# A change to a kernel

A Trainium2 kernel in raw Bass. Each change is traced through the code before it is run; then its result is given, and at the end why.

## The inputs

From the reference program:

~~~python
D_MODEL = 1024
BATCH = 1
SEQ = 512
DEPTH = 2
N_MIXERS = 2
N_HEADS = 8
QK_NOPE_DIM = 128
QK_ROPE_DIM = 64
V_HEAD_DIM = 128
Q_LORA_RANK = 512
KV_LORA_RANK = 256
ROPE_THETA = 10000.0
Q_BLOCK = 128
POOL_WINDOWS = (2, 4, 8, 16)
N_POOL_GROUPS = len(POOL_WINDOWS)
POOL_GROUP_DIM = D_MODEL // N_POOL_GROUPS
D_FF_DENSE = 2688
N_EXPERTS = 8
TOP_K = 2
D_FF_EXPERT = 1344
MOE_BLOCK = 256
RMS_EPS = 1e-6
N_MLA_LAYERS = (DEPTH + 1) // 2
N_POOL_LAYERS = DEPTH // 2
kernel_name = "hybrid_mla_pool_moe_decoder"
_drawn_inputs = setup_inputs
def setup_inputs(seed: int = 0) -> dict:
    key = jax.random.key(seed)
    ks = iter(jax.random.split(key, 32))
    def w(shape, fan_in):
        return jax.random.normal(next(ks), shape, jnp.float32) * (fan_in ** -0.5)
    def gain(shape):
        return 1.0 + 0.05 * jax.random.normal(next(ks), shape, jnp.float32)
    LA, LB = N_MLA_LAYERS, N_POOL_LAYERS
    x = jax.random.normal(next(ks), (BATCH, SEQ, D_MODEL), jnp.float32)
    positions = (jnp.arange(SEQ, dtype=jnp.int32)[None, :]
                 + jax.random.randint(next(ks), (BATCH, 1), 0, 1024, dtype=jnp.int32))
    return {
        "x": x,
        "positions": positions,
        "attn_norm": gain((DEPTH, D_MODEL)),
        "ffn_norm": gain((DEPTH, D_MODEL)),
        "mla_w_down": w((LA, D_MODEL, Q_LORA_RANK + KV_LORA_RANK + QK_ROPE_DIM), D_MODEL),
        "mla_q_norm": gain((LA, Q_LORA_RANK)),
        "mla_w_uq": w((LA, Q_LORA_RANK, N_HEADS * (QK_NOPE_DIM + QK_ROPE_DIM)), Q_LORA_RANK),
        "mla_kv_norm": gain((LA, KV_LORA_RANK)),
        "mla_w_ukv": w((LA, KV_LORA_RANK, N_HEADS * (QK_NOPE_DIM + V_HEAD_DIM)), KV_LORA_RANK),
        "mla_w_o": w((LA, N_HEADS * V_HEAD_DIM, D_MODEL), N_HEADS * V_HEAD_DIM),
        "pool_w": w((LB, N_POOL_GROUPS, POOL_GROUP_DIM, POOL_GROUP_DIM), POOL_GROUP_DIM),
        "pool_scale": gain((LB, D_MODEL)),
        "ffn_w_gate": w((LA, D_MODEL, D_FF_DENSE), D_MODEL),
        "ffn_w_up": w((LA, D_MODEL, D_FF_DENSE), D_MODEL),
        "ffn_w_down": w((LA, D_FF_DENSE, D_MODEL), D_FF_DENSE),
        "moe_router": w((LB, D_MODEL, N_EXPERTS), D_MODEL),
        "moe_w_gate": w((LB, N_EXPERTS, D_MODEL, D_FF_EXPERT), D_MODEL),
        "moe_w_up": w((LB, N_EXPERTS, D_MODEL, D_FF_EXPERT), D_MODEL),
        "moe_w_down": w((LB, N_EXPERTS, D_FF_EXPERT, D_MODEL), D_FF_EXPERT),
        "final_norm": gain((D_MODEL,)),
    }
def setup_inputs(seed=0):
    import zlib
    import numpy as np
    out = dict(_drawn_inputs(seed))
    spreads = {}
    factors = {'mla_q_norm': 2.741}
    for name, (base, spread) in spreads.items():
        noise = np.random.default_rng([zlib.crc32(name.encode()), seed]).standard_normal(out[name].shape)
        drawn = base * np.exp(spread * noise) if base else spread * noise
        out[name] = __import__('jax').numpy.asarray(drawn.astype(out[name].dtype))
    for name, factor in factors.items():
        out[name] = (out[name] * factor).astype(out[name].dtype)
    return out
~~~

## The kernel

This version passes the check below. Parts that the changes do not touch are left out, as marked.

~~~python
from contextlib import ExitStack
import concourse.bass as bass
import numpy as np
from concourse import mybir
F32 = mybir.dt.float32
F32R = mybir.dt.float32r
BF16 = mybir.dt.bfloat16
I32 = mybir.dt.int32
ACT = mybir.ActivationFunctionType
ALU = mybir.AluOpType
AX = mybir.AxisListType
P = 128
D = 1024
S = 512
T = S // P
KD = D // P
H = 8
NOPE = 128
ROPE = 64
# ... lines 20 to 25 left out
FG = 3
# ... lines 27 to 29 left out
FEF = FE // P
FTAIL = FE - FEF * P
WINDOWS = (2, 4, 8, 16)
WMAX = max(WINDOWS)
GD = D // len(WINDOWS)
EPS = 1e-6
SCALE = (NOPE + ROPE) ** -0.5
# ... lines 37 to 46 left out
ROUND = 1.5 * 2.0 ** 23
TWO_PI = (6.28125, 0.00193500518798828125, 2 * np.pi - 6.28125 - 0.00193500518798828125)
PI_IN = 3.1415925
UNIT = 1024
SLOTS = 8
STAGES = 8
STAGES_OWN = 6
class plan_weights:
    def __init__(self):
        self.at = {}
        flat = []
        def add(name, slots, stages, twice=()):
# ... lines 59 to 74 left out
        last, uses, seen = {}, [0] * STAGES, {}
# ... lines 76 to 101 left out
def trunk(nc, a, out):
    plan = plan_weights()
    with ExitStack() as ctx:
        def sb(name, shape, dt=F32):
            return ctx.enter_context(nc.sbuf_tensor(name, shape, dt))
        def sem(name):
            return ctx.enter_context(nc.semaphore(name))
        bank = [ctx.enter_context(nc.psum_tensor(f"bank{b}", [P, 512], F32)) for b in range(8)]
        w_hi = sb("w_hi", [P, SLOTS, UNIT], F32R)
        w_lo = sb("w_lo", [P, SLOTS, UNIT], F32R)
# ... lines 112 to 120 left out
        ident = sb("ident", [P, P])
# ... lines 122 to 126 left out
        band = sb("band", [P, 4, P + WMAX])
        band0 = sb("band0", [P, 4, WMAX])
        krT = sb("krT", [P, S])
        qr_now = sb("qr_now", [P, S])
        router = sb("router", [P, KD, E])
# ... lines 132 to 143 left out
        posi = sb("posi", [P, T], I32)
# ... lines 145 to 148 left out
        cqT_hi, cqT_lo = (m[:, 0:4 * S].rearrange("p (k s) -> p k s", k=4) for m in (act_hi_mem, act_lo_mem))
        ckvT_hi, ckvT_lo = (m[:, 4 * S:6 * S].rearrange("p (k s) -> p k s", k=2) for m in (act_hi_mem, act_lo_mem))
        f_hi, f_lo = (m[:, 0:FG * S].rearrange("p (k s) -> p k s", k=FG) for m in (act_hi_mem, act_lo_mem))
        def view(at, n, k=None):
            v = scratch[:, at:at + n]
            return v if k is None else v.rearrange("p (k n) -> p k n", k=k)
        xn = view(0, T * D, T)
# ... lines 156 to 158 left out
        freq = view(5120, ROPE // 2)
        posf = view(5152, T)
        angle, turns, folded, over = (view(5184 + P * n, P, T) for n in range(4))
        trig_arg = view(7808, 384).rearrange("p (a t n) -> p a t n", a=3, t=T)
        gain = view(8192, D)
        qn = view(0, 1024, 2)
# ... lines 165 to 170 stand in the diff
        f_silu = view(4096, 1024, 2)
        f_act = view(5120, 1024, 2)
        xnT = [view(4096 + 1024 * n, 1024, 8) for n in range(2)]
        pscale = view(6144, 1024)
# ... lines 175 to 178 left out
        band_first = view(7168, 4 * (P + WMAX), 4)
# ... lines 180 to 182 left out
        yT = view(6144, KD * C, KD)
        xT = view(6144 + KD * C, KD * C, KD)
# ... lines 185 to 187 left out
        y_in = view(0, 8 * D, 8)
        def stage(s):
            return stage_own[:, s, :] if s < STAGES_OWN else stage_more[:, s - STAGES_OWN, :]
        xbuf = nc.dram_tensor("xbuf", (XROWS, D), F32, kind="Internal").ap()
# ... lines 192 to 197 stand in the diff
        pos_landed = sem("pos_landed")
        router_landed = sem("router_landed")
        pscale_landed = sem("pscale_landed")
# ... lines 201 to 219 left out
        xn_ready = sem("xn_ready")
        dve_step = sem("dve_step")
        trig_ready = sem("trig_ready")
# ... lines 223 to 230 left out
        cT_lo = sem("cT_lo")
# ... lines 232 to 234 left out
        ropeT_done = sem("ropeT_done")
        qr_ready = sem("qr_ready")
# ... lines 237 to 263 left out
        z_done = sem("z_done")
# ... lines 265 to 286 left out
        gains = {"attn0": a["attn_norm"][0:1], "ffn0": a["ffn_norm"][0:1], "attn1": a["attn_norm"][1:2],
# ... lines 288 to 296 left out
        def _(sp):
            def load(name, j, pieces, i=0, job=0):
                back = plan.back(name, j)
                if name in ("step", "tail"):
                    sp.wait_ge(expert_used, plan.unit(name, j, i, job) - (back - 1) + (AHEAD - plan.split))
                elif name == "pre":
                    sp.wait_ge(weight_lo, plan.split)
                elif back is not None:
                    sp.wait_ge(weight_lo, plan.unit(name, j, i, job) - (back - 1))
                s = plan.stage(name, j)
                for dst, src in pieces(stage(s)):
                    sp.dma_start(dst, src).then_inc(landed[s], 16)
            def cols(st, k, n):
                return st[:, 0:k * n].rearrange("p (k n) -> p k n", k=k)
            def x_in(t):
                sp.dma_start(h[:, t, :], a["x"][0, t * P:(t + 1) * P, :]).then_inc(x_landed[t], 16)
# ... lines 313 to 318 stand in the diff
            for k in range(4, 6):
                rows("down", k)
            x_in(2)
# ... lines 322 to 324 left out
            for j in range(2):
                load("rope", j, lambda st: [(st[:, m * 512:m * 512 + 512].rearrange("p (h n) -> p h n", h=H),
                                             w_uq[:, 2 * j + m, :].rearrange("p (h n) -> p h n", h=H)[:, :, NOPE:])
                                            for m in range(2)])
            with sp.Fori(0, H // 2) as pair:
# ... lines 330 to 334 left out
            with sp.Fori(0, FI) as i:
# ... lines 336 to 347 left out
            sp.wait_ge(routed, 1)
            jobs = sp.value_load(table[0:1, 0:1], min_val=E, max_val=JMAX)
            with sp.Fori(0, jobs) as job:
                e = sp.value_load(table[0:1, bass.ds(job + 1, 1)], min_val=0, max_val=E - 1)
                e_next = sp.value_load(table[0:1, bass.ds(job + 2, 1)], min_val=0, max_val=E - 1)
# ... lines 353 to 356 left out
                with sp.Fori(0, (FEF - 2) // 2) as i:
# ... lines 358 to 365 left out
                sp.wait_ge(scattered, 16 * 2 * T)
                sp.wait_ge(xT_done, 1)
# ... lines 368 to 371 left out
            sp.wait_ge(out_stored, 16 * T)
        @block.gpsimd
        def _(pool):
            steps = [0]
            def link(ins):
                steps[0] += 1
                ins.then_inc(pool_step, 1)
                pool.wait_ge(pool_step, steps[0])
            g = nc.gpsimd
            g.memset(eps_t[:, :], EPS).then_inc(eps_ready, 1)
            g.memset(ident[:, :], 0.0)
            link(g.memset(ident_b[:, :], 0.0))
            for m in (ident, ident_b):
# ... lines 385 to 391 stand in the diff
            link(g.memset(before_b[:, :], 1.0))
            g.affine_select(out=causal[:, :], in_=causal[:, :], compare_op=ALU.is_ge, fill=NEG, base=0,
                            pattern=[[-1, P]], channel_multiplier=1)
            g.affine_select(out=before_b[:, :], in_=before_b[:, :], compare_op=ALU.is_ge, fill=0.0, base=-1,
                            pattern=[[1, P]], channel_multiplier=-1).then_inc(consts_ready, 1)
            pool.dma_start(gain_c[:, 0:QR], a["mla_q_norm"].partition_broadcast(P).rearrange("p o d -> p (o d)")
                           ).then_inc(gainc_landed, 16)
            pool.dma_start(gain_c[:, QR:], a["mla_kv_norm"].partition_broadcast(P).rearrange("p o d -> p (o d)")
# ... lines 400 to 406 left out
            for n, w in enumerate(WINDOWS):
                g.memset(band[:, n, :], 1.0 / w)
                g.iota(band0[:, n, :], [[1, WMAX]], base=1, channel_multiplier=0, allow_small_or_imprecise_dtypes=True
# ... lines 410 to 415 left out
            for n, w in enumerate(WINDOWS):
                for m, width in ((band, P + WMAX), (band0, WMAX)):
# ... lines 418 to 421 left out
                link(g.tensor_tensor(band[:, n, 0:P], band[:, n, 0:P], ident[:, :], ALU.subtract))
                link(g.tensor_tensor(band0[:, n, :], band0[:, n, :], ident[:, 0:WMAX], ALU.subtract))
            pool.sem_inc(consts_ready, 1)
            pool.wait_ge(down_freed, KD)
            half = (JMAX + 2) // 2 * C
            for rows in (xbuf[0:half, :], xbuf[half:, :], ybuf[E * C:, :]):
                pool.dma_start(rows.rearrange("(p r) (c n) -> p (r c) n", p=ZP, n=P),
                               zeros[0:ZP, :].unsqueeze(1).broadcast_to([ZP, rows.shape[0] // ZP * (D // P), P])
                               ).then_inc(zero_stored, 16)
            pool.wait_ge(pv_done, H)
            pool.wait_ge(pT_dve, H)
            pool.wait_ge(xn_ready, T)
            g.iota(iota_c, [[1, C]], base=0, channel_multiplier=0, allow_small_or_imprecise_dtypes=True
                   ).then_inc(iotas_ready, 1)
            link(g.tensor_copy(band_first, band[:, :, :]))
            g.tensor_copy(band_first[:, :, 0:WMAX], band0[:, :, :]).then_inc(consts_ready, 1)
            pool.dma_start(gain, gains["ffn0"].partition_broadcast(P).rearrange("p o d -> p (o d)")).then_inc(gain_landed, 16)
            pool.wait_ge(xn_ready, 2 * T)
            pool.dma_start(gain, gains["attn1"].partition_broadcast(P).rearrange("p o d -> p (o d)")).then_inc(gain_landed, 16)
            pool.dma_start(pscale, a["pool_scale"].partition_broadcast(P).rearrange("p o d -> p (o d)")
                           ).then_inc(pscale_landed, 16)
            pool.wait_ge(xn_ready, 3 * T)
            pool.dma_start(gain, gains["ffn1"].partition_broadcast(P).rearrange("p o d -> p (o d)")).then_inc(gain_landed, 16)
            pool.wait_ge(routed, 1)
            pool.wait_ge(zero_stored, 48)
            for c in range(2 * T):
                pool.indirect_dma_start(out=xbuf, out_offset=bass.IndirectOffsetOnAxis(ap=dest[:, c:c + 1], axis=0),
                                        in_=xn[:, c % T, :], in_offset=None).then_inc(scattered, 16)
# ... lines 450 to 470 left out
        def _(act):
            s = nc.scalar
            steps = [0]
            def link(ins):
                steps[0] += 1
                ins.then_inc(act_step, 1)
                act.wait_ge(act_step, steps[0])
            def split(name, j, i=0, job=0, n=UNIT, parts=P):
                st, sl = plan.stage(name, j), plan.slot(name, j)
                act.wait_ge(landed[st], plan.landed(name, j, i, job))
                s.copy(w_hi[0:parts, sl, 0:n], stage(st)[0:parts, 0:n]).then_inc(weight_hi, 1)
            def norm_std(q, t):
                link(s.activation(xn[:, t, :], h[:, t, :], ACT.Square, scale=D ** -0.5, accum_out=sumsq[:, q:q + 1]))
# ... lines 484 to 490 left out
            act.dma_start(posi[:, :], a["positions"].rearrange("o (t p) -> p (o t)", p=P),
                          allow_slow_non_contiguous=True).then_inc(pos_landed, 16)
            act.dma_start(freq, a["rope_freq"].partition_broadcast(P).rearrange("p o d -> p (o d)")
                          ).then_inc(freq_landed, 16)
# ... lines 495 to 499 left out
            def c_std_of(t):
                if t < T - 1:
                    act.wait_ge(c_done, t + 1)
                else:
                    act.wait_ge(down_freed, KD)
                b = 4 + 2 * (t % 2)
                s.activation(cn[:, t % 2, 0:QR], bank[b][:, :], ACT.Square, scale=QR ** -0.5, accum_out=sumsq[:, 16 + t:17 + t])
                link(s.activation(cn[:, t % 2, QR:QR + KVR], bank[b + 1][:, 0:KVR], ACT.Square, scale=KVR ** -0.5,
                                  accum_out=sumsq[:, 20 + t:21 + t]))
                s.activation(rms[:, 16 + t:17 + t], sumsq[:, 16 + t:17 + t], ACT.Sqrt, bias=eps_t[:, 0:1])
                s.activation(rms[:, 20 + t:21 + t], sumsq[:, 20 + t:21 + t], ACT.Sqrt, bias=eps_t[:, 0:1]).then_inc(c_std, 1)
            def c_hi(t):
                act.wait_ge(cT_done, t + 1)
                tok = slice(t * P, (t + 1) * P)
                s.copy(cqT_hi[:, :, tok], bank[2][:, :].rearrange("p (k n) -> p k n", k=4))
                s.copy(ckvT_hi[:, :, tok], bank[3][:, 0:2 * P].rearrange("p (k n) -> p k n", k=2)).then_inc(cT_hi, 1)
# ... lines 516 to 523 left out
            x_std(2)
            x_std(3)
            act.wait_ge(trig_ready, 1)
            s.activation(sin_t[:, :, 32:64], trig_arg[:, 0], ACT.Sin)
# ... lines 528 to 535 stand in the diff
            c_hi(1)
            c_std_of(2)
            for j in range(4):
                act.wait_ge(down_freed, j + 1)
# ... lines 540 to 546 stand in the diff
                s.mul(qn[:, hd, :], bank[4][:, :], SCALE).then_inc(q_ready, 1)
            c_hi(2)
            c_std_of(3)
# ... lines 550 to 557 stand in the diff
            q_out(0, 1)
            act.wait_ge(k_done, 2)
            for j in range(2):
                split("pair", j, 1)
            def attention(pair, more, between):
# ... lines 563 to 574 left out
                def head_out(hd):
                    act.wait_ge(pv_done, pair * 2 + hd + 1)
                    s.copy(oT_hi[:, bass.ds(pair * 2 + hd, 1), :], bank[3][:, :].unsqueeze(1)).then_inc(o_hi, 1)
# ... lines 578 to 584 left out
                if more:
                    s.copy(qr_now[:, :].unsqueeze(1), qrT[:, bass.ds(pair + 1, 1), :])
# ... lines 587 to 599 left out
            with act.Fori(0, H // 2 - 2) as pair:
                attention(pair, True, next_pair(pair))
            attention(H // 2 - 2, True, lambda place: [split("wo", k) for k in ((0,), (1, 2), (3,), (4, 5))[place]])
            act.wait_ge(k_done, H)
            attention(H // 2 - 1, False, lambda place: [split("wo", k) for k in ((6,), (7,), (), ())[place]])
# ... lines 605 to 642 left out
            for d in range(KD):
                act.wait_ge(z_done, d + 1)
# ... lines 645 to 683 left out
            act.dma_start(gain, gains["final"].partition_broadcast(P).rearrange("p o d -> p (o d)")).then_inc(final_landed, 16)
# ... lines 685 to 696 left out
        def _(pe):
            t_ = nc.tensor
            def mm3(dst, st_hi, st_lo, mv_hi, mv_lo, start, stop, check=False):
                t_.matmul(dst, st_lo, mv_hi, start=start, stop=False, skip_group_check=check)
                t_.matmul(dst, st_hi, mv_lo, start=False, stop=False, skip_group_check=check)
                return t_.matmul(dst, st_hi, mv_hi, start=False, stop=stop, skip_group_check=check)
# ... lines 703 to 705 left out
            def transposes(src, banks):
                for k in range(8):
                    last = t_.transpose(bank[banks[k // 4]][:, k % 4 * P:k % 4 * P + P], src[:, k * P:(k + 1) * P], ident[:, :])
                return last
            def norm_T(q, t, banks=(0, 1)):
                pe.wait_ge(xn_ready, q + 1)
# ... lines 712 to 714 left out
                transposes(xn[:, t, :], banks).then_inc(xnT_done, 1)
            def tok(t):
                return slice(t * P, (t + 1) * P)
            def down(t, between=None):
# ... lines 719 to 722 left out
                def part(k, half):
                    lo, hi = ((0, QR), (QR, DOWN))[half]
                    sl = weights("down", k)
                    return mm3(bank[b + half][:, 0:hi - lo], hnT_hi[:, k, tok(t)], hnT_lo[:, k, tok(t)],
                               w_hi[:, sl, lo:hi], w_lo[:, sl, lo:hi], k == 0, k == KD - 1)
                for k in range(KD):
                    if k == 6 and between:
                        between()
                    for half in range(2):
                        last = part(k, half)
# ... lines 733 to 736 left out
            def latents_T(t):
                pe.wait_ge(c_ready, t + 1)
                if t:
                    pe.wait_ge(cT_lo, t)
                for k in range(7):
                    last = t_.transpose(bank[2 + k // 4][:, k % 4 * P:k % 4 * P + P], cn[:, t % 2, k * P:(k + 1) * P],
                                        ident[:, :])
# ... lines 744 to 747 left out
            down(1, lambda: norm_T(2, 2))
            norm_T(3, 3)
            latents_T(0)
# ... lines 751 to 770 stand in the diff
                return m[:, k, hd, :]
            def wkv(part, k):
                m = (w_hi, w_lo)[part][:, plan.slot("pair", 1), :].rearrange("p (k h n) -> p k h n", k=2, h=2)
                return m[:, k]
            def q_head(pair, hd, first=False):
                if not first:
                    pe.wait_ge(q_ready, 2 * pair + hd)
                weights("pair", 0, pair)
                for k in range(4):
                    last = mm3(bank[4][:, :], wq(0, k, hd), wq(1, k, hd), cqT_hi[:, k, :], cqT_lo[:, k, :], k == 0, k == 3)
                last.then_inc(q_done, 1)
            def k_head(pair, hd, first=False):
# ... lines 783 to 785 left out
                for k in range(2):
                    last = mm3(bank[5][:, :], wkv(0, k)[:, hd, 0:NOPE], wkv(1, k)[:, hd, 0:NOPE],
                               ckvT_hi[:, k, :], ckvT_lo[:, k, :], k == 0, k == 1)
                last.then_inc(k_done, 1)
            def values(pair, first=False):
# ... lines 791 to 793 left out
                for t in range(T):
                    for k in range(2):
                        last = mm3(bank[6 + t // 2][:, t % 2 * 256:t % 2 * 256 + 256].rearrange("p (h n) -> p h n", h=2),
                                   ckvT_hi[:, k, tok(t)], ckvT_lo[:, k, tok(t)], wkv(0, k)[:, :, NOPE:], wkv(1, k)[:, :, NOPE:],
                                   k == 0, k == 1)
                last.then_inc(v_done, 1)
# ... lines 800 to 817 stand in the diff
                def scores(hd):
                    if hd == 0:
                        pe.wait_ge(q_ready, pair * 2 + 2)
                        pe.wait_ge(k_ready, pair * 2 + 2)
                    r = slice(ROPE * hd, ROPE * hd + ROPE)
                    for qb in range(T):
# ... lines 824 to 826 left out
                        t_.matmul(dst[:, 0:n], qn[:, hd, tok(qb)], kn[:, hd, 0:n], start=True, stop=False)
                        t_.matmul(dst[:, 0:n], qr_now[r, tok(qb)], krT[r, 0:n], start=False, stop=False)
                        t_.matmul(dst[:, tok(qb)], ident_b[:, :], causal[:, :], start=False, stop=True
                                  ).then_inc(scores_done, 1)
                def turn(hd):
                    for qb in range(T):
                        pe.wait_ge(probs_ready, pair * 8 + 4 * hd + qb + 1)
                        at = qb * (qb + 1) // 2 * P
                        for kb in range(qb + 1):
                            col = (qb - kb) * P + (256 if kb == 3 else 0)
                            last = t_.transpose(bank[min(kb, 2)][:, col:col + P],
                                                probs[:, hd, at + kb * P:at + kb * P + P], ident[:, :])
                    last.then_inc(pT_done, 1)
                def head_out(hd):
# ... lines 841 to 843 left out
                    for kb, at in enumerate((0, 512, 896, 1152)):
                        last = t_.matmul(bank[3][:, kb * P:S], v_nat[:, kb, hd * VD:(hd + 1) * VD],
# ... lines 846 to 853 left out
            def next_pair(pair):
                def filler(place):
                    if place == 0:
                        q_head(pair + 1, 0)
                    elif place == 1:
                        k_head(pair + 1, 0)
                    elif place == 2:
                        values(pair + 1)
                        q_head(pair + 1, 1)
# ... lines 863 to 865 left out
            with pe.Fori(0, H // 2 - 1) as pair:
                attention(pair, next_pair(pair))
            def wo_part(t, k):
                sl = weights("wo", k)
                for half in range(2):
                    at = slice(512 * half, 512 * half + 512)
                    last = mm3(bank[4 + 2 * (t % 2) + half][:, :], oT_hi[:, k, tok(t)], oT_lo[:, k, tok(t)],
# ... lines 873 to 877 left out
            def first_heads(place):
                if place == 2:
                    pe.wait_ge(v_ready, H)
# ... lines 881 to 894 left out
            for k in range(H):
# ... lines 896 to 898 left out
            def gate_or_up(i, j, q):
                sl = weights("ffn", 2 * j + q, i)
                for k in range(KD):
                    last = mm3(bank[2 * (j % 2) + q][:, :], w_hi[:, sl, k * P:(k + 1) * P], w_lo[:, sl, k * P:(k + 1) * P],
                               hnT_hi[:, k, :], hnT_lo[:, k, :], k == 0, k == KD - 1)
                return last
            def first_tile():
                for lo, hi in ((0, S - P), (S - P, S)):
                    if lo:
                        pe.wait_ge(xnT_lo, 2 * T)
                    for q in range(2):
                        sl = weights("ffn", q)
# ... lines 911 to 915 left out
                        for k in range(KD):
                            last = mm3(bank[q][:, lo:hi], w_hi[:, sl, k * P:(k + 1) * P], w_lo[:, sl, k * P:(k + 1) * P],
                                       hnT_hi[:, k, lo:hi], hnT_lo[:, k, lo:hi], k == 0 and lo == 0, k == KD - 1 and hi == S,
                                       check=True)
                return last
            def ffn(i, first=False):
# ... lines 922 to 930 left out
                sl = [weights("ffn", 2 * FG + j, i) for j in range(FG)]
                pe.wait_ge(act_lo, i * FG + 2)
                for half in range(2):
                    at = slice(512 * half, 512 * half + 512)
                    for j in range(FG):
                        if j == 2 and half == 0:
                            pe.wait_ge(act_lo, i * FG + 3)
                        for t in range(T):
# ... lines 939 to 942 left out
                            last = mm3(bank[4 + t][:, :], f_hi[:, j, tok(t)], f_lo[:, j, tok(t)],
                                       w_hi[:, sl[j], at], w_lo[:, sl[j], at], j == 0, j == FG - 1)
                            if j == FG - 1:
                                last.then_inc(ffn_done, 1)
            ffn(0, first=True)
# ... lines 948 to 962 stand in the diff
                    sl = weights("pool", g // 2)
                    for k in range(2):
                        at = ((g % 2) * 2 + k) * GD
                        last = mm3(bank[mix_bank[t] + g // 2][:, g % 2 * GD:g % 2 * GD + GD],
                                   zT_hi[:, 2 * g + k, tok(t)], zT_lo[:, 2 * g + k, tok(t)],
                                   w_hi[:, sl, at:at + GD], w_lo[:, sl, at:at + GD], k == 0, k == 1)
                if groups[-1] == 3:
                    last.then_inc(mix_done, 1)
            def rows_T(t):
                pe.wait_ge(xn_ready, 3 * T + t + 1)
                pe.wait_ge(xnT_hi, 2 * T + t)
                pe.wait_ge(xnT_lo, 2 * T + t)
                transposes(xn[:, t, :], (6, 7)).then_inc(xnT_done, 1)
            def logits(t):
                pe.wait_ge(xnT_hi, 2 * T + t + 1)
                pe.wait_ge(xnT_lo, 2 * T + t + 1)
                for k in range(KD):
                    last = t_.matmul(bank[2][0:E, tok(t)], router[:, k, :], xnT[t % 2][:, k, :], start=k == 0, stop=k == KD - 1)
# ... lines 981 to 986 left out
            pe.wait_ge(z_lo, KD)
# ... lines 988 to 999 left out
            for t in range(T):
                last = t_.transpose(bank[2][:, t * E:(t + 1) * E], logitsT[:, tok(t)], ident[0:E, 0:E])
            last.then_inc(logits_done, 1)
            pe.wait_ge(chosen, 1)
            for t in range(T):
                for c in range(t + 1):
                    last = t_.matmul(bank[5][:, t * E:(t + 1) * E], (before_b if c == t else ones_b)[:, :], picked[:, c, :],
                                     start=c == 0, stop=c == t)
            for c in range(T):
                last = t_.matmul(bank[5][:, T * E:(T + 1) * E], ones_b[:, :], picked[:, c, :], start=c == 0, stop=c == T - 1)
            last.then_inc(rank_done, 1)
            x_banks = ((1, 0), (7, 3), (3, 6))
            def first_x():
                pe.wait_ge(sel_ready, 1)
                for k in range(KD):
# ... lines 1015 to 1039 left out
            def down_tile(name, j, par, prod, i=0, job=0, first=False, final=False):
# ... lines 1041 to 1043 left out
                for k in range(KD):
                    col = k % 3 * C
                    last = t_.matmul(bank[4 + k // 3][:, col:col + C], w[0:n, k * P:(k + 1) * P], e_act[0:n, par, :],
                                     start=first and k % 3 == 0, stop=final, skip_group_check=True)
# ... lines 1048 to 1056 left out
            with pe.Fori(0, jobs) as job:
                acts = job * MACTS + FT
                turns = (FEF - 2) // 2 - 1
# ... lines 1060 to 1064 left out
                with pe.Fori(0, turns) as i:
# ... lines 1066 to 1069 left out
                down_tile("step", 3, 1, acts + (2 * turns + 2), turns, job)
                gate_up("step", 4, 1, turns, job)
# ... lines 1072 to 1082 left out
                for q in range(2):
                    for k in range(KD):
                        last = t_.transpose(bank[4 + 2 * q + k // 4][0:CH, k % 4 * P:k % 4 * P + P], yT[:, k, q * CH:(q + 1) * CH],
                                            ident[:, :])
                last.then_inc(y_nat_done, 1)
        @block.vector
        def _(dve):
            v = nc.vector
            steps = [0]
            def link(ins):
                steps[0] += 1
                ins.then_inc(dve_step, 1)
                dve.wait_ge(dve_step, steps[0])
            def split(name, j, i=0, job=0, n=UNIT, parts=P):
                st, sl = plan.stage(name, j), plan.slot(name, j)
                dve.wait_ge(weight_hi, plan.unit(name, j, i, job) + 1)
                v.tensor_tensor(w_lo[0:parts, sl, 0:n], stage(st)[0:parts, 0:n], w_hi[0:parts, sl, 0:n],
                                ALU.subtract).then_inc(weight_lo, 1)
            def norm_rows(q, t):
# ... lines 1102 to 1108 stand in the diff
                dve.wait_ge(xnT_hi, q + 1)
                for b in range(2):
                    at = (slice(None), slice(4 * b, 4 * b + 4), slice(t * P, (t + 1) * P))
                    last = v.tensor_tensor(hnT_lo[at], bank[banks[b]][:, :].rearrange("p (k n) -> p k n", k=4), hnT_hi[at],
                                           ALU.subtract)
                last.then_inc(xnT_lo, 1)
            def rotate(out_, tmp, q, heads, t):
                n = len(range(*t.indices(T)))
                shape = [P, n, heads, ROPE]
                half = [P, n, heads, ROPE // 2]
                v.tensor_tensor(out_, q, cos_t[:, t, :].unsqueeze(2).broadcast_to(shape), ALU.mult)
                v.tensor_tensor(tmp[..., 0:32], q[..., 32:64], sin_t[:, t, 0:32].unsqueeze(2).broadcast_to(half), ALU.mult)
                link(v.tensor_tensor(tmp[..., 32:64], q[..., 0:32], sin_t[:, t, 32:64].unsqueeze(2).broadcast_to(half),
                                     ALU.mult))
                return v.tensor_tensor(out_, out_, tmp, ALU.add)
            def latents(t):
                dve.wait_ge(c_std, t + 1)
                v.reciprocal(rms[:, 16 + t:17 + t], rms[:, 16 + t:17 + t])
                link(v.reciprocal(rms[:, 20 + t:21 + t], rms[:, 20 + t:21 + t]))
                b = 4 + 2 * (t % 2)
                c = cn[:, t % 2, :]
                v.scalar_tensor_tensor(c[:, 0:QR], bank[b][:, :], rms[:, 16 + t:17 + t], gain_c[:, 0:QR], ALU.mult, ALU.mult)
                v.scalar_tensor_tensor(c[:, QR:QR + KVR], bank[b + 1][:, 0:KVR], rms[:, 20 + t:21 + t], gain_c[:, QR:],
                                       ALU.mult, ALU.mult)
                kr = c[:, QR + KVR:DOWN]
                link(rotate(kr.unsqueeze(1).unsqueeze(1), krope_tmp[:, 0, :].unsqueeze(1).unsqueeze(1),
                            bank[b + 1][:, KVR:KVR + ROPE].unsqueeze(1).unsqueeze(1), 1, slice(t, t + 1)))
                v.tensor_copy(c[:, DOWN:DOWN + ROPE], kr).then_inc(c_ready, 1)
            def latents_lo(t):
                dve.wait_ge(cT_hi, t + 1)
                tok = slice(t * P, (t + 1) * P)
                v.tensor_tensor(cqT_lo[:, :, tok], bank[2][:, :].rearrange("p (k n) -> p k n", k=4), cqT_hi[:, :, tok],
                                ALU.subtract)
# ... lines 1142 to 1148 stand in the diff
            norm_rows(1, 1)
            for k in range(4, 8):
                split("down", k, n=DOWN)
# ... lines 1152 to 1178 stand in the diff
            latents_lo(1)
            latents(2)
            for j in range(4):
# ... lines 1182 to 1189 stand in the diff
                v.tensor_copy(kn[:, hd, :], bank[5][:, :]).then_inc(k_ready, 1)
            def v_out(hd):
                for b in range(2):
                    last = v.tensor_copy(v_nat[:, 2 * b:2 * b + 2, hd * VD:(hd + 1) * VD],
# ... lines 1194 to 1197 left out
            latents(3)
# ... lines 1199 to 1203 left out
            dve.wait_ge(ropeT_done, T)
# ... lines 1205 to 1211 left out
            def attention(pair, more, between):
                def softmax(hd):
# ... lines 1214 to 1218 left out
                    def divide(qb):
# ... lines 1220 to 1224 left out
                        v.tensor_scalar(probs[:, hd, at:at + n], probs[:, hd, at:at + n], row_inv[:, col:col + 1], None,
                                        ALU.mult).then_inc(probs_ready, 1)
# ... lines 1227 to 1235 left out
                def head_out(hd):
                    dve.wait_ge(o_hi, pair * 2 + hd + 1)
                    at = bass.ds(pair * 2 + hd, 1)
                    v.tensor_tensor(oT_lo[:, at, :], bank[3][:, :].unsqueeze(1), oT_hi[:, at, :],
                                    ALU.subtract).then_inc(o_lo, 1)
# ... lines 1241 to 1265 left out
            def add_attention(t):
                if t < T - 1:
                    dve.wait_ge(wo_done, t + 1)
                else:
                    dve.wait_ge(wo_freed, H)
# ... lines 1271 to 1286 left out
            def ffn_act(i, j):
# ... lines 1288 to 1292 left out
                v.tensor_tensor(f_lo[:, j, :], f_act[:, j % 2, :], f_hi[:, j, :], ALU.subtract).then_inc(act_lo, 1)
            def pool_scale():
                dve.wait_ge(pscale_landed, 16)
                for j in range(2):
# ... lines 1297 to 1299 left out
                    v.tensor_tensor(w, w, scale.unsqueeze(2).broadcast_to([P, 2, 2, GD]), ALU.mult).then_inc(pool_scaled, 1)
            def ffn(i, following, scaling=None):
# ... lines 1302 to 1308 left out
                for half in range(2):
                    following(half)
                    at = slice(512 * half, 512 * half + 512)
                    for t in range(T):
                        dve.wait_ge(ffn_done, i * 8 + 4 * half + t + 1)
                        v.tensor_tensor(h[:, t, at], bank[4 + t][:, :], h[:, t, at], ALU.add).then_inc(h_ffn, 1)
# ... lines 1315 to 1319 left out
            for d in range(KD):
                dve.wait_ge(z_hi, d + 1)
                v.tensor_tensor(zT_lo[:, d, :], bank[d][:, :], zT_hi[:, d, :], ALU.subtract).then_inc(z_lo, 1)
# ... lines 1323 to 1374 left out
            v.tensor_tensor(picked[:, :, :], first, second, ALU.add).then_inc(chosen, 1)
# ... lines 1376 to 1459 left out
~~~

## The check

Each version is built for the chip and then run in the instruction-level simulator with its race detector on. The run must end, and the outputs must be finite and agree with the reference within bounds. A version can fail by a data race, a semaphore race, a deadlock, NaN or inf, wrong values, a read of memory that it has not written, or a refusal by the build. The simulator fills memory that was never written with NaN and refuses most reads of bytes that still belong to an earlier tile. The race detector takes semaphore waits and drains, with what follows from them, as order. Queue order serves between TensorE's matmuls and transposes, except in the row-tile case below; on another engine it does not order a compute instruction's write after an earlier compute instruction's read, whatever the distance. It also counts as data races, when nothing orders them, two engines on one PSUM bank and 32-partition quadrant, reads included; two matmuls from different row tiles of one tiling mode into one bank and quadrant; and two Pool instructions in which different Q7 cores both read or both write the same 16 partitions, the cores being counted from each operand's start partition. A wait on an engine's compute instruction covers its earlier compute instructions. Most reads of SBUF or PSUM bytes last written under another tensor's name are refused, padding included.

## Change 1, to the kernel above

~~~diff
--- before.py
+++ after.py
@@ -165,6 +165,7 @@
         kn = view(1024, 1024, 2)
         v_nat = view(2048, 1024, T)
         qrT = view(3072, 2048, H // 2)
+        rope_bank = (0, 1, 4, 0)
         rotated, rope_tmp = ([view(1024 + (t % 2) * 1024 + 512 * n, 512) for t in range(T)] for n in range(2))
         probs = view(5120, 2560, 2)
         probsT = view(7680, 1280)
@@ -192,6 +193,7 @@
         ybuf = nc.dram_tensor("ybuf", (JMAX * C, D), F32, kind="Internal").ap()
         landed = [sem(f"landed{s}") for s in range(STAGES)]
         x_landed = [sem(f"x_landed{t}") for t in range(T)]
+        attn_gain_landed = sem("attn_gain_landed")
         gain_landed = sem("gain_landed")
         gainc_landed = sem("gainc_landed")
         freq_landed = sem("freq_landed")
@@ -313,6 +315,7 @@
             def rows(name, k):
                 load(name, k, lambda st: [(st[:, 0:rows_of[name].shape[1]], rows_of[name][k * P:(k + 1) * P, :])])
             x_in(0)
+            sp.dma_start(gain, gains["attn0"].partition_broadcast(P).rearrange("p o d -> p (o d)")).then_inc(attn_gain_landed, 16)
             for k in range(4):
                 rows("down", k)
             x_in(1)
@@ -385,7 +388,6 @@
                 last = g.affine_select(out=m[:, :], in_=m[:, :], compare_op=ALU.not_equal, fill=1.0, base=0,
                                        pattern=[[-1, P]], channel_multiplier=1)
             last.then_inc(consts_ready, 1)
-            pool.dma_start(gain, gains["attn0"].partition_broadcast(P).rearrange("p o d -> p (o d)")).then_inc(gain_landed, 16)
             g.memset(causal[:, :], 0.0)
             g.memset(zeros[:, :], 0.0)
             g.memset(ones_b[:, :], 1.0)
@@ -528,8 +530,8 @@
             s.activation(cos_t[:, :, 0:32], trig_arg[:, 1], ACT.Sin)
             s.activation(cos_t[:, :, 32:64], trig_arg[:, 1], ACT.Sin)
             s.activation(sin_t[:, :, 0:32], trig_arg[:, 2], ACT.Sin).then_inc(trig_done, 1)
+            c_std_of(0)
             norm_hi(2, 2)
-            c_std_of(0)
             norm_hi(3, 3)
             c_hi(0)
             c_std_of(1)
@@ -540,7 +542,7 @@
                 split(("rope", "pair")[j // 2], j % 2)
             def qr_out(t):
                 act.wait_ge(ropeT_done, t + 1)
-                s.mul(qrT[:, :, t * P:(t + 1) * P], bank[t % 2][:, :].rearrange("p (k n) -> p k n", k=4), SCALE
+                s.mul(qrT[:, :, t * P:(t + 1) * P], bank[rope_bank[t]][:, :].rearrange("p (k n) -> p k n", k=4), SCALE
                       ).then_inc(qr_ready, 1)
             def q_out(pair, hd):
                 act.wait_ge(q_done, 2 * pair + (hd + 1))
@@ -550,8 +552,8 @@
             qr_out(0)
             c_hi(3)
             qr_out(1)
+            qr_out(2)
             q_out(0, 0)
-            qr_out(2)
             qr_out(3)
             act.wait_ge(qr_ready, T)
             s.copy(qr_now[:, :], qrT[:, 0, :])
@@ -751,20 +753,19 @@
             down(2)
             latents_T(1)
             def rope_q(t):
-                if t < 2:
-                    pe.wait_ge(cT_lo, t + 1)
-                else:
-                    pe.wait_ge(qr_ready, t - 1)
+                pe.wait_ge(cT_lo, t + 1)
+                if t == 3:
+                    pe.wait_ge(qr_ready, 1)
                 for k in range(4):
                     sl = weights("rope", k // 2)
                     at = slice(k % 2 * 512, k % 2 * 512 + 512)
-                    last = mm3(bank[t % 2][:, :], cqT_hi[:, k, tok(t)], cqT_lo[:, k, tok(t)], w_hi[:, sl, at], w_lo[:, sl, at],
+                    last = mm3(bank[rope_bank[t]][:, :], cqT_hi[:, k, tok(t)], cqT_lo[:, k, tok(t)], w_hi[:, sl, at], w_lo[:, sl, at],
                                k == 0, k == 3)
                 last.then_inc(rope_done, 1)
             def rope_T(t):
                 pe.wait_ge(rope_ready, t + 1)
                 for k in range(4):
-                    last = t_.transpose(bank[t % 2][:, tok(k)], rotated[t][:, tok(k)], ident[:, :])
+                    last = t_.transpose(bank[rope_bank[t]][:, tok(k)], rotated[t][:, tok(k)], ident[:, :])
                 last.then_inc(ropeT_done, 1)
             def wq(part, k, hd):
                 m = (w_hi, w_lo)[part][:, plan.slot("pair", 0), :].rearrange("p (k h n) -> p k h n", k=4, h=2)
@@ -800,18 +801,17 @@
             down(3, lambda: rope_q(0))
             latents_T(2)
             rope_q(1)
+            rope_q(2)
             rope_T(0)
             latents_T(3)
-            pe.wait_ge(cT_lo, 3)
-            rope_q(2)
             rope_T(1)
-            pe.wait_ge(cT_lo, T)
-            q_head(0, 0, True)
             rope_q(3)
             rope_T(2)
+            pe.wait_ge(qr_ready, 3)
+            q_head(0, 0, True)
             k_head(0, 0, True)
+            rope_T(3)
             values(0, True)
-            rope_T(3)
             q_head(0, 1)
             k_head(0, 1)
             def attention(pair, filler):
@@ -948,15 +948,15 @@
             with pe.Fori(0, FI - 1) as i:
                 ffn(i + 1)
             pe.wait_ge(consts_ready, 4)
-            for t in range(T):
-                pe.wait_ge(xn_ready, 2 * T + t + 1)
-                for d in range(KD):
-                    n = P + WMAX if t < T - 1 else P
-                    bands = (band_first if t == 0 else band)[:, d // 2, 0:n]
-                    last = t_.matmul(bank[d][:, t * P:t * P + n], xn[:, t, d * P:(d + 1) * P], bands,
-                                     start=t == 0, stop=t == T - 1, skip_group_check=True)
-                    if t == T - 1:
-                        last.then_inc(z_done, 1)
+            for t, d in [(t, d) for t in range(2) for d in range(KD)] + [(t, d) for d in range(KD) for t in range(2, T)]:
+                if d == 0:
+                    pe.wait_ge(xn_ready, 2 * T + t + 1)
+                n = P + WMAX if t < T - 1 else P
+                bands = (band_first if t == 0 else band)[:, d // 2, 0:n]
+                last = t_.matmul(bank[d][:, t * P:t * P + n], xn[:, t, d * P:(d + 1) * P], bands,
+                                 start=t == 0, stop=t == T - 1, skip_group_check=True)
+                if t == T - 1:
+                    last.then_inc(z_done, 1)
             mix_bank = (0, 2, 4, 0)
             def mix(t, groups):
                 for g in groups:
@@ -1102,7 +1102,10 @@
                 dve.wait_ge(std_ready, q + 1)
                 col = q if q < 4 * T else q - 4 * T
                 link(v.reciprocal(rms[:, col:col + 1], rms[:, col:col + 1]))
-                dve.wait_ge(gain_landed, 16 * (q // T + 1))
+                if q < T:
+                    dve.wait_ge(attn_gain_landed, 16)
+                else:
+                    dve.wait_ge(gain_landed, 16 * (q // T))
                 v.scalar_tensor_tensor(xn[:, t, :], h[:, t, :], rms[:, col:col + 1], gain, ALU.mult, ALU.mult
                                        ).then_inc(xn_ready, 1)
             def norm_lo(q, t, banks=(0, 1)):
@@ -1142,7 +1145,22 @@
                 v.tensor_copy(krT[:, tok], bank[3][:, 2 * P:3 * P])
                 v.tensor_tensor(ckvT_lo[:, :, tok], bank[3][:, 0:2 * P].rearrange("p (k n) -> p k n", k=2),
                                 ckvT_hi[:, :, tok], ALU.subtract).then_inc(cT_lo, 1)
+            dve.wait_ge(pos_landed, 16)
+            dve.wait_ge(freq_landed, 16)
+            link(v.tensor_copy(posf, posi[:, :]))
+            link(v.tensor_tensor(angle, posf.unsqueeze(2).broadcast_to([P, T, 32]),
+                                 freq.unsqueeze(1).broadcast_to([P, T, 32]), ALU.mult))
+            link(v.tensor_scalar(turns, angle, 1 / (2 * np.pi), ROUND, ALU.mult, ALU.add))
+            link(v.tensor_scalar(turns, turns, ROUND, None, ALU.subtract))
             norm_rows(0, 0)
+            for part in TWO_PI:
+                link(v.scalar_tensor_tensor(angle, turns, -part, angle, ALU.mult, ALU.add))
+            link(v.tensor_scalar(over, angle, np.pi / 2, 2 * np.pi, ALU.is_gt, ALU.mult))
+            link(v.scalar_tensor_tensor(folded, angle, np.pi / 2, over, ALU.add, ALU.subtract))
+            v.tensor_scalar(trig_arg[:, 0], angle, PI_IN, -PI_IN, ALU.min, ALU.max)
+            v.tensor_scalar(trig_arg[:, 1], folded, PI_IN, -PI_IN, ALU.min, ALU.max)
+            link(v.tensor_scalar(over, angle, -1.0, None, ALU.mult))
+            v.tensor_scalar(trig_arg[:, 2], over, PI_IN, -PI_IN, ALU.min, ALU.max).then_inc(trig_ready, 1)
             norm_lo(0, 0)
             for k in range(4):
                 split("down", k, n=DOWN)
@@ -1152,27 +1170,12 @@
             norm_lo(1, 1)
             norm_rows(2, 2)
             norm_rows(3, 3)
-            dve.wait_ge(pos_landed, 16)
-            dve.wait_ge(freq_landed, 16)
-            link(v.tensor_copy(posf, posi[:, :]))
-            link(v.tensor_tensor(angle, posf.unsqueeze(2).broadcast_to([P, T, 32]),
-                                 freq.unsqueeze(1).broadcast_to([P, T, 32]), ALU.mult))
-            link(v.tensor_scalar(turns, angle, 1 / (2 * np.pi), ROUND, ALU.mult, ALU.add))
-            link(v.tensor_scalar(turns, turns, ROUND, None, ALU.subtract))
-            for part in TWO_PI:
-                link(v.scalar_tensor_tensor(angle, turns, -part, angle, ALU.mult, ALU.add))
-            link(v.tensor_scalar(over, angle, np.pi / 2, 2 * np.pi, ALU.is_gt, ALU.mult))
-            link(v.scalar_tensor_tensor(folded, angle, np.pi / 2, over, ALU.add, ALU.subtract))
-            v.tensor_scalar(trig_arg[:, 0], angle, PI_IN, -PI_IN, ALU.min, ALU.max)
-            v.tensor_scalar(trig_arg[:, 1], folded, PI_IN, -PI_IN, ALU.min, ALU.max)
-            link(v.tensor_scalar(over, angle, -1.0, None, ALU.mult))
-            v.tensor_scalar(trig_arg[:, 2], over, PI_IN, -PI_IN, ALU.min, ALU.max).then_inc(trig_ready, 1)
             dve.wait_ge(counts_ready, len(WINDOWS))
             v.reciprocal(band0[:, :, :], band0[:, :, :]).then_inc(counts_inv, 1)
             dve.wait_ge(trig_done, 1)
             dve.wait_ge(gainc_landed, 32)
+            latents(0)
             norm_lo(2, 2)
-            latents(0)
             norm_lo(3, 3)
             latents_lo(0)
             latents(1)
@@ -1182,8 +1185,10 @@
                 split(("rope", "pair")[j // 2], j % 2)
             def rotate_q(t):
                 dve.wait_ge(rope_done, t + 1)
+                if t == 2:
+                    dve.wait_ge(ropeT_done, 1)
                 shape = "p (t h n) -> p t h n"
-                q, out_, tmp = (m.rearrange(shape, t=1, h=H) for m in (bank[t % 2][:, :], rotated[t], rope_tmp[t]))
+                q, out_, tmp = (m.rearrange(shape, t=1, h=H) for m in (bank[rope_bank[t]][:, :], rotated[t], rope_tmp[t]))
                 rotate(out_, tmp, q, H, slice(t, t + 1)).then_inc(rope_ready, 1)
             def k_out(pair, hd):
                 dve.wait_ge(k_done, 2 * pair + (hd + 1))
~~~

### Trace

1. Hunks in order.
   - `rope_bank = (0, 1, 4, 0)` is added.
   - A semaphore `attn_gain_landed` is added.
   - The attn0 load into `gain` (scratch 8192 to 9216) moves from the Pool queue to SP.
   - On ScalarE, `c_std_of(0)` moves ahead of `norm_hi(2, 2)`, `qr_out` reads `rope_bank[t]`, and `qr_out(2)` moves ahead of `q_out(0, 0)`.
   - On TensorE, `rope_q` has new waits and banks, `rope_T` new banks, and the prologue a new order.
   - The pooling matmuls on banks 0 to 7 are reordered.
   - `norm_rows` has new gain waits.
   - On VectorE, the trig block moves to the front and `latents(0)` moves ahead of `norm_lo(2, 2)`.
   - `rotate_q` has new banks and a `ropeT_done` wait.

2. Gain counts. Pool's remaining `gain_landed` increments are ffn0, attn1 and ffn1, reaching 16, 32 and 48. The new wait is `16 * (q // T)`: 16 for q=4 to 7, 32 for 8 to 11, 48 for 12 to 15. For q=0 to 3 the wait is `attn_gain_landed` 16, which one DMA meets. The ffn0 load overwrites `gain` only after `pool.wait_ge(xn_ready, T)`, so the four attn0 readers are finished. `gains` is defined before the SP function. An F32 to F32 broadcast load without cast is allowed on SP; the Trainium skill's DMA page keeps only cast, accumulate and indirect work for GpSimd. The new semaphore has a single producer.

3. Trig block. It waits `pos_landed` and `freq_landed`, both from DMAs issued by ScalarE near its start. Does anything before them on ScalarE need VectorE? The lines just above are left out, but the visible lines before them only define helpers. The chain turns → angle → over → folded keeps its links. `norm_rows(0, 0)` in the middle writes only `rms` and `xn` (0 to 4096), apart from 5152 to 5696 and 7808 to 8192. `trig_ready` now arrives earlier, and the Sin reads still wait for it. Whether a left-out view, `stage_more` for instance, overlaps 5152 to 5696 cannot be seen.

4. `c_std_of(0)` before `norm_hi(2, 2)`. It waits `c_done` 1, from `down(0)`. `norm_T(2, 2)` sits inside `down(1)`, so `down(0)` does not need `norm_hi(2)`. VectorE finishes all eight down splits and `norm_lo(1, 1)` before `latents(0)`. `latents(0)` waits `c_std` 1, no longer behind `norm_hi(2)`, and follows the `trig_done` and `gainc_landed` waits. Then `norm_lo(2, 2)` gives `xnT_lo` 3. No cycle. `c_std_of(2)` comes after `c_hi(0)`, which waited `cT_done` 1.

5. Rope, first trips. `rope_q(0)` writes bank 0 after `cT_lo` 1. That increment is in `latents_lo(0)`, after `norm_lo(3, 3)`, so the last reads of banks 0 and 1 are covered. `rope_q(1)` takes bank 1 with `cT_lo` 2.

6. `rope_q(2)` into bank 4. The earlier contents are `down(2)`, read by `c_std_of(2)` and `latents(2)`. `rope_q(2)` waits `cT_lo` 3, which needs `latents_T(2)`, which waits `c_ready` 3, the end of `latents(2)`. Both readers are finished. Can `cT_lo` 3 arrive before `rope_T(0)` is issued? `c_hi(2)` on ScalarE needs only `cT_done` 3, and it precedes `qr_out(0)`. VectorE's call order there is left out, but before `latents_lo(2)` it could only hold work such as `rotate_q(0)` or `rotate_q(1)`, whose matmuls are already issued.

7. The removed wait `qr_ready, t - 1` for t=2 also protected `rotated`. `rotated[2]` is `rotated[0]` (1024 to 1536), and `rope_tmp[2]` is `rope_tmp[0]`. Could `rotate_q(2)` overwrite them under `rope_T(0)`? `dve.wait_ge(ropeT_done, 1)` orders the transposes. It also orders `rotate_q(0)`'s unlinked final add, since `rope_T(0)` waited `rope_ready` 1. This wait does not hang: `rope_T(0)` needs just `rope_ready` 1 and comes directly after `rope_q(2)`.

8. t=3. `rope_q(3)` reuses bank 0 and waits `qr_ready` 1, so `qr_out(0)` has read it. `rotate_q(3)` reuses `rotated[1]`. `rope_T(1)` precedes `rope_q(3)` on TensorE, so `rope_done` 4 covers it, and `rope_T(1)` had waited `rope_ready` 2. That closes both the buffer and `rope_tmp`.

9. Bank 4 handover. `rope_T(2)` writes it after `rope_ready` 3, and `qr_out(2)` reads it after `ropeT_done` 3. TensorE then waits `qr_ready` 3 before `q_head(0, 0, True)`. ScalarE runs qr_out 0, c_hi(3), qr_out 1, qr_out 2, then `q_out(0, 0)`. Had `qr_out(2)` stayed behind `q_out`, this would be a cycle; the move prevents it. `c_hi(3)` needs `latents_T(3)`, issued before `rope_T(1)`. Count: `qr_ready` is 1, 2, 3 without any later TensorE work.

10. `rope_T(3)` is now before `values(0, True)`. Would VectorE hold `rotate_q(3)` behind `v_out` or `k_out`? `kn` (1024 to 2048) and `v_nat` (2048 to 3072) overlay `rotated`, so those outputs belong after the `rope_T` transposes that read the bytes they overwrite. If they stand after `rotate_q(3)`, `rope_ready` 4 needs only `rope_q(3)`. `k_head(0, 1)`'s predecessor output waits for `k_done` 1, from `k_head(0, 0, True)`, already issued. The exact calls are left out.

11. Removed `cT_lo` waits. `rope_q(3)` waits `cT_lo` 4 before `q_head`, `k_head` and `values`, so all latents are split. Bank 5 was read by `latents(2)` and banks 6 and 7 by `latents(3)`; both are covered. Later, scores wait `q_ready` 2, after `qr_out(3)` on ScalarE, so bank 0 is free.

12. Pooling. t=0 and t=1 run over all d; then for each d come t=2 and t=3. In bank d the order remains 0, 1, 2, 3, with `start` on t=0 only and columns 0:144, 128:272, 256:400, 384:512. The waits at d=0 reach `xn_ready` 2T+3 and 2T+4 before any d=1 use. `z_done` counts d=0 to 7 in order. ScalarE reads bank d only after its last matmul, while TensorE moves on to other banks.

13. No fault is found. The riskiest new access is `rope_q(2)` in bank 4 with `rotate_q(2)` on the shared buffers. The lines `pe.wait_ge(cT_lo, t + 1)`, `dve.wait_ge(ropeT_done, 1)` and `pe.wait_ge(qr_ready, 3)` close it. What remains is the left-out VectorE call order and scratch views. The forecast is a pass.

Verdict before the run: it passes the check (chance of passing: 86 in 100).

### Result

The version passed the check.

## Why change 1 passed

A near version deadlocked:

~~~text
DeadlockException: Deadlock detected!
simulate(): machine quiescent with 11 timeline(s) still parked — deadlock:
  Core 0: PE waits for ACT, ACT waits for PE.
  The program has branches, so an instruction said to be still to come may never run.
  Core 0: PE is stuck at I-1610 (EventSemaphore, just before kernel.py:702): qr_ready (Sem157) is 2 and must be >= 3. ACT I-683 (Activation, kernel.py:545) would add 1, but comes 1 instruction after I-681, where ACT is stuck; 1 more instruction would add to it.
[cut]
~~~

From that version to this one:

~~~diff
--- before.py
+++ after.py
@@ -553,6 +553,6 @@
             c_hi(3)
             qr_out(1)
+            qr_out(2)
             q_out(0, 0)
-            qr_out(2)
             qr_out(3)
             act.wait_ge(qr_ready, T)
~~~

The riskiest point is the handover of bank 4. `rope_bank` puts `rope_q(2)` and `rope_T(2)` there, and `q_head(0, 0, True)` then writes the same bank. TensorE therefore runs `pe.wait_ge(qr_ready, 3)` before that head, so that `qr_out(2)` has read the bank.

The wait is safe only if the third increment needs nothing that comes after it on TensorE. Here ScalarE issues `qr_out(0)`, `qr_out(1)` and `qr_out(2)` before `q_out(0, 0)`, and `qr_out(2)` waits for `ropeT_done` 3, from `rope_T(2)`, which TensorE issues before the wait.

The near version had `q_out(0, 0)` first. It waits for `q_done` 1, which only `q_head(0, 0, True)` gives. The message shows `qr_ready` at 2 where 3 is needed, with PE waiting for ACT and ACT for PE. ACT I-683, one instruction after the stuck I-681, is likely `qr_out(2)`, and I-681 likely waits for `q_done`; the message names no semaphore for it. The rule comes from the code: each engine's stream waits in order, so no increment may stand behind a wait that needs it.

The reuse of `rotated[0]` and `rope_tmp[0]` at t=2 is guarded by `dve.wait_ge(ropeT_done, 1)`; at t=3 the order `rope_T(1)`, `rope_q(3)` on TensorE does it through `rope_done` 4. A version without that wait was not run.

On a chip. No chip run of this version is shown, and a pass in the simulator leaves that open.

The trace in hindsight. The forecast was right. Step 9 decided it: it names the cycle that would follow if `qr_out(2)` stayed behind `q_out(0, 0)`, and the near version's message shows `qr_ready` at 2 against 3. Steps 7 and 8 close the reused `rotated` and `rope_tmp` buffers from printed lines. 

Steps 3, 6 and 10 left doubts on left-out lines: scratch views that might overlap the trig buffers, and the VectorE call order around the rotations and head outputs. The pass settles for this check that none of them causes a failure. It does not show the unseen order itself.

To carry over. When a change adds a wait before a PSUM bank is handed to a new writer, walk the engine that must give the increment and check that no earlier wait on it needs the work held behind the new wait.
